# A change to a kernel

A Trainium2 kernel in Tile. Each change is traced through the code before it is run; then its result is given, and at the end why.

## The reference

~~~python
import jax, jax.numpy as jnp
from jax import lax
import numpy as np
D_MODEL = 2048
BATCH = 1
SEQ = 256
DEPTH = 2
N_A = DEPTH // 2
N_B = DEPTH - N_A
MIX_W = D_MODEL
MEM_HEADS = 4
MEM_HEAD_DIM = 128
MEM_W = MEM_HEADS * MEM_HEAD_DIM
CHUNK = 128
G_HEADS = 12
G_DIM = 128
G_W = G_HEADS * G_DIM
MLA_HEADS = 12
NOPE_DIM = 128
ROPE_DIM = 64
V_DIM = 128
Q_RANK = 512
KV_RANK = 512
Q_BLOCK = 128
ROPE_THETA = 10000.0
D_FF = 5632
CONV_W = 3
EPS = 1e-6
kernel_name = "yoco_gmlp_mla_memxattn_convffn"
def rmsnorm(x, g):
    x32 = x.astype(jnp.float32)
    y = x32 * lax.rsqrt(jnp.mean(x32 * x32, axis=-1, keepdims=True) + EPS)
    return (y * g.astype(jnp.float32)).astype(x.dtype)
def rope_tables(positions, dtype):
    inv = 1.0 / (ROPE_THETA ** (jnp.arange(0, ROPE_DIM, 2, dtype=jnp.float32) / ROPE_DIM))
    ang = positions.astype(jnp.float32)[..., None] * inv
    return jnp.cos(ang).astype(dtype), jnp.sin(ang).astype(dtype)
def apply_rope(x, cos, sin):
    x1, x2 = jnp.split(x, 2, axis=-1)
    return jnp.concatenate([x1 * cos - x2 * sin, x2 * cos + x1 * sin], axis=-1)
def spatial_gating(z_u, z_v, g_v, w_sp, b_sp):
    B, S, _ = z_u.shape
    u = jax.nn.gelu(z_u, approximate=False)
    v = rmsnorm(jax.nn.gelu(z_v, approximate=False), g_v)
    vb = v.reshape(B, S // CHUNK, CHUNK, G_HEADS, G_DIM)
    w = w_sp * jnp.tril(jnp.ones((CHUNK, CHUNK), w_sp.dtype))
    sv = jnp.einsum('gts,bnsgc->bntgc', w, vb) + b_sp.T[None, None, :, :, None]
    return u * sv.reshape(B, S, G_W)
def mla_attention(q_lat, g_q_lat, w_uq, w_uk, w_uv, c_kv, k_rope, cos, sin):
    B, S, _ = q_lat.shape
    q = (rmsnorm(q_lat, g_q_lat) @ w_uq).reshape(B, S, MLA_HEADS, NOPE_DIM + ROPE_DIM)
    q_nope = q[..., :NOPE_DIM]
    q_rope = apply_rope(q[..., NOPE_DIM:], cos[:, :, None, :], sin[:, :, None, :])
    n_blk = S // Q_BLOCK
    scale = (NOPE_DIM + ROPE_DIM) ** -0.5
    k_pos = jnp.arange(S)
    def to_blocks(t):
        return jnp.moveaxis(t.reshape(B, n_blk, Q_BLOCK, *t.shape[2:]), 1, 0)
    def block(args):
        qn, qr, i = args
        qa = jnp.einsum('bqhn,rhn->bqhr', qn, w_uk)
        s = (jnp.einsum('bqhr,bkr->bhqk', qa, c_kv)
             + jnp.einsum('bqhp,bkp->bhqk', qr, k_rope)).astype(jnp.float32) * scale
        q_pos = i * Q_BLOCK + jnp.arange(Q_BLOCK)
        s = jnp.where(k_pos[None, :] <= q_pos[:, None], s, -jnp.inf)
        p = jax.nn.softmax(s, axis=-1).astype(c_kv.dtype)
        o_lat = jnp.einsum('bhqk,bkr->bqhr', p, c_kv)
        return jnp.einsum('bqhr,rhv->bqhv', o_lat, w_uv)
    o = lax.map(block, (to_blocks(q_nope), to_blocks(q_rope), jnp.arange(n_blk)))
    return jnp.moveaxis(o, 0, 1).reshape(B, S, MLA_HEADS * V_DIM)
def memory_attention(q_m, mem, g_mem, w_mem_kv):
    B, S, _ = q_m.shape
    M = mem.shape[1]
    q = q_m.reshape(B, S, MEM_HEADS, MEM_HEAD_DIM)
    kv = rmsnorm(mem, g_mem) @ w_mem_kv
    k = kv[..., :MEM_W].reshape(B, M, MEM_HEADS, MEM_HEAD_DIM)
    v = kv[..., MEM_W:].reshape(B, M, MEM_HEADS, MEM_HEAD_DIM)
    s = jnp.einsum('bshd,bmhd->bhsm', q, k).astype(jnp.float32) * (MEM_HEAD_DIM ** -0.5)
    p = jax.nn.softmax(s, axis=-1).astype(v.dtype)
    return jnp.einsum('bhsm,bmhd->bshd', p, v).reshape(B, S, MEM_W)
def conv_ffn(h, w_up, cw, cb, w_down):
    S = h.shape[1]
    a = h @ w_up
    ap = jnp.pad(a, ((0, 0), (CONV_W - 1, 0), (0, 0)))
    c = sum(ap[:, k:k + S] * cw[k] for k in range(CONV_W)) + cb
    gate, val = c[..., :D_FF], c[..., D_FF:]
    return (jax.nn.silu(gate) * val) @ w_down
def setup_inputs(seed: int = 0) -> dict:
    key = jax.random.key(seed)
    ks = jax.random.split(key, 26)
    def nrm(k, shape, scale):
        return jax.random.normal(k, shape, jnp.float32) * scale
    def gain(k, shape):
        return 1.0 + 0.05 * jax.random.normal(k, shape, jnp.float32)
    D = D_MODEL
    return {
        "x": nrm(ks[0], (BATCH, SEQ, D), 1.0),
        "mem": nrm(ks[1], (BATCH, 256, D), 1.0),
        "positions": (jnp.arange(SEQ, dtype=jnp.int32)[None, :]
                      + jax.random.randint(ks[2], (BATCH, 1), 0, 1024, dtype=jnp.int32)),
        "g_mix": gain(ks[3], (DEPTH, D)),
        "g_ffn": gain(ks[4], (DEPTH, D)),
        "g_final": gain(ks[5], (D,)),
        "w_in_a": nrm(ks[6], (N_A, D, 2 * G_W + MEM_W), D ** -0.5),
        "g_v": gain(ks[7], (N_A, G_W)),
        "w_sp": nrm(ks[8], (N_A, G_HEADS, CHUNK, CHUNK), CHUNK ** -0.5),
        "b_sp": 1.0 + 0.1 * jax.random.normal(ks[9], (N_A, G_HEADS, CHUNK), jnp.float32),
        "g_kv": gain(ks[10], (D,)),
        "w_kv_a": nrm(ks[11], (D, KV_RANK + ROPE_DIM), D ** -0.5),
        "g_kv_lat": gain(ks[12], (KV_RANK,)),
        "w_in_b": nrm(ks[13], (N_B, D, Q_RANK + MEM_W), D ** -0.5),
        "g_q_lat": gain(ks[14], (N_B, Q_RANK)),
        "w_uq": nrm(ks[15], (N_B, Q_RANK, MLA_HEADS * (NOPE_DIM + ROPE_DIM)), Q_RANK ** -0.5),
        "w_uk": nrm(ks[16], (N_B, KV_RANK, MLA_HEADS, NOPE_DIM), KV_RANK ** -0.5),
        "w_uv": nrm(ks[17], (N_B, KV_RANK, MLA_HEADS, V_DIM), KV_RANK ** -0.5),
        "g_mem": gain(ks[18], (DEPTH, D)),
        "w_mem_kv": nrm(ks[19], (DEPTH, D, 2 * MEM_W), D ** -0.5),
        "w_out": nrm(ks[20], (DEPTH, MIX_W, D), MIX_W ** -0.5),
        "w_ffn_up": nrm(ks[21], (DEPTH, D, 2 * D_FF), D ** -0.5),
        "conv_w": nrm(ks[22], (DEPTH, CONV_W, 2 * D_FF), CONV_W ** -0.5),
        "conv_b": nrm(ks[23], (DEPTH, 2 * D_FF), 0.01),
        "w_ffn_down": nrm(ks[24], (DEPTH, D_FF, D), D_FF ** -0.5),
    }
def reference(x, mem, positions, g_mix, g_ffn, g_final, w_in_a, g_v, w_sp, b_sp,
              g_kv, w_kv_a, g_kv_lat, w_in_b, g_q_lat, w_uq, w_uk, w_uv,
              g_mem, w_mem_kv, w_out, w_ffn_up, conv_w, conv_b, w_ffn_down):
    cos, sin = rope_tables(positions, x.dtype)
    c_kv = None
    k_rope = None
    for l in range(DEPTH):
        if l == N_A:
            kv = rmsnorm(x, g_kv) @ w_kv_a
            c_kv = rmsnorm(kv[..., :KV_RANK], g_kv_lat)
            k_rope = apply_rope(kv[..., KV_RANK:], cos, sin)
        h = rmsnorm(x, g_mix[l])
        if l < N_A:
            z = h @ w_in_a[l]
            main = spatial_gating(z[..., :G_W], z[..., G_W:2 * G_W], g_v[l], w_sp[l], b_sp[l])
            q_m = z[..., 2 * G_W:]
        else:
            j = l - N_A
            z = h @ w_in_b[j]
            main = mla_attention(z[..., :Q_RANK], g_q_lat[j], w_uq[j], w_uk[j], w_uv[j],
                                 c_kv, k_rope, cos, sin)
            q_m = z[..., Q_RANK:]
        mo = memory_attention(q_m, mem, g_mem[l], w_mem_kv[l])
        x = x + jnp.concatenate([main, mo], axis=-1) @ w_out[l]
        x = x + conv_ffn(rmsnorm(x, g_ffn[l]), w_ffn_up[l], conv_w[l], conv_b[l], w_ffn_down[l])
    return rmsnorm(x, g_final)
_drawn_inputs = setup_inputs
def setup_inputs(seed=0):
    import zlib
    import numpy as np
    out = dict(_drawn_inputs(seed))
    spreads = {}
    factors = {'g_v': 3.061,
     'g_kv': 5.241,
     'g_kv_lat': 5.228,
     'g_q_lat': 8.0,
     'g_mem': 8.0,
     'conv_b': 6.249}
    for name, (base, spread) in spreads.items():
        noise = np.random.default_rng([zlib.crc32(name.encode()), seed]).standard_normal(out[name].shape)
        drawn = base * np.exp(spread * noise) if base else spread * noise
        out[name] = __import__('jax').numpy.asarray(drawn.astype(out[name].dtype))
    for name, factor in factors.items():
        out[name] = (out[name] * factor).astype(out[name].dtype)
    return out
~~~

## The kernel

This version passes the check below. Parts that the changes do not touch are left out, as marked.

~~~python
import math
from contextlib import ExitStack, nullcontext
import concourse.bass as bass
import concourse.tile as tile
from concourse import mybir
from concourse.masks import make_identity
F32 = mybir.dt.float32
F32R = mybir.dt.float32r
I32 = mybir.dt.int32
BF16 = mybir.dt.bfloat16
AF = mybir.ActivationFunctionType
ALU = mybir.AluOpType
AX = mybir.AxisListType
P = 128
D = 2048
S = 256
NB = D // P
GH = 12
GW = GH * 128
MH = 4
MW = 512
FF = 5632
FB = FF // P
QR = 512
KR = 512
ROPE = 64
HALF = ROPE // 2
THETA = 10000.0
# ... lines 29 to 36 stand in the diff
    for _ in range(count):
        e = math.floor(math.log2(rest)) if rest > 0 else 0
        q = 2.0 ** (e - bits + 1)
        p = math.floor(rest / q) * q
        pieces.append(p)
        rest -= p
        if rest <= 0:
            break
    return pieces
def two_pi_pieces(scale, bits, count):
    from fractions import Fraction
    digits = Fraction(
        "6.283185307179586476925286766559005768394338798750211641949889184615632812572417997256069650684234136"
# ... lines 50 to 52 left out
    for _ in range(count):
# ... lines 54 to 63 left out
class Kernel:
# ... lines 65 to 73 left out
    def uid(self, s):
        self.n += 1
        return f"{s}_{self.n}"
    def psum(self, dt=F32):
        return self.ps.tile([P, 512], dt, tag="ps", name=self.uid("ps"))
    def tmp(self, pool, shape, tag, bufs=2, dt=F32):
        return pool.tile(shape, dt, tag=tag, name=self.uid(tag), bufs=bufs)
    def split_tile(self, tag, moves=False):
        w = self.wp.tile([P, 1088], F32R, tag=tag, name=self.uid(tag), bufs=4 if tag == "whi" else 5)
        return w[:, :1024] if moves else w[:, 19 : 19 + 1024]
    def chunk(self, src, nk, ncol, gains=None, heads=None, moves=False):
        nc, n = self.nc, nk * ncol
# ... lines 86 to 92 stand in the diff
                o = lambda x: view(x)[:, :, 2 * c0 : 2 * c1].rearrange("p k (h c) -> p k h c", h=2)
                nc.scalar.activation(o(hi), s[:, :, :, c0:c1], AF.Copy)
                nc.vector.tensor_tensor(o(lo), s[:, :, :, c0:c1], o(hi).bitcast(F32), ALU.subtract)
            return view(hi), view(lo)
        if gains is None:
            nc.scalar.activation(hi[:, :n], raw[:, :n], AF.Copy)
            nc.vector.tensor_tensor(lo[:, :n], raw[:, :n], hi[:, :n].bitcast(F32), ALU.subtract)
        else:
            for k in range(nk):
                s = slice(k * ncol, (k + 1) * ncol)
                nc.scalar.activation(hi[:, s], raw[:, s], AF.Copy, scale=gains[k])
                nc.vector.scalar_tensor_tensor(
                    lo[:, s], raw[:, s], gains[k], hi[:, s].bitcast(F32), ALU.mult, ALU.subtract
                )
        return view(hi), view(lo)
    def stacked(self, src, nk, ncol, gains):
        nc, n = self.nc, nk * ncol
        raw, full = (self.wp.tile([P, 1024], F32, tag="raw", name=self.uid("raw"), bufs=4) for _ in range(2))
        nc.sync.dma_start(out=raw[:, :n].rearrange("p (k c) -> p k c", k=nk), in_=src)
        v3 = lambda x: x[:, :n].rearrange("p (k c) -> p k c", k=nk)
        g3 = gains.rearrange("p (k a) -> p k a", a=1).to_broadcast([P, nk, ncol])
        nc.vector.tensor_tensor(v3(full), v3(raw), g3, ALU.mult)
        blocks = []
        for i, tag in enumerate(("whi", "wlo")):
# ... lines 117 to 123 left out
    def rows(self, w, c0, ncol):
# ... lines 125 to 133 left out
    def gemm_fm(self, src, kbs, nblk, rhs, evict, nk=2, gain=None, hooks={}):
        accs = [self.psum() for _ in range(nblk)]
        chunks = list(range(0, len(kbs), nk))
        def split(c):
            g = None if gain is None else [gain(kbs[c + i]) for i in range(nk)]
            hi, lo = self.chunk(src(kbs[c], nk), nk, nblk * P, g)
# ... lines 140 to 146 left out
        for n, c in enumerate(chunks):
            self.mm_fm(split(c))
            for f in hooks.get(n, ()):
                f()
        for b in range(nblk):
            evict(b, accs[b])
# ... lines 153 to 158 left out
    def gemm_tm(self, src, nkb, ncol, lhs, evict, nk=2, gain=None, hooks={}, late=0):
        accs = [self.psum() for _ in range(2)]
        nch = nkb // nk
        order = lambda *engines: self.tc.manual_schedule(engines=set(engines)) if late else nullcontext()
        ET = mybir.EngineType
        def half(c, tb, hi, lo, cols=slice(0, ncol)):
            for i in range(nk):
                k = c * nk + i
                self.mm_tm(accs[tb][:, cols], lhs(k), tb, hi[:, i, cols], lo[:, i, cols], k == 0, k == nkb - 1)
        kept = []
        with order(ET.PE):
            for c in range(nch):
                g = None if gain is None else [gain(c * nk + i) for i in range(nk)]
                hi, lo = self.chunk(src(c * nk, nk), nk, ncol, g, moves=True)
                half(c, 0, hi, lo)
                if c < nch - late:
# ... lines 175 to 177 left out
                for f in hooks.get(c, ()):
                    f()
            with order(ET.DVE, ET.Activation):
                if late:
                    evict(0, accs[0])
                for c, hi, lo in kept[:-1]:
                    half(c, 1, hi, lo)
                if late:
                    c, hi, lo = kept[-1]
                    half(c, 1, hi, lo, slice(0, ncol // 2))
                    evict(1, accs[1], 0)
                    rest, cols = self.psum(), slice(ncol // 2, ncol)
                    for i in range(nk):
                        self.mm_tm(rest[:, cols], lhs(c * nk + i), 1, hi[:, i, cols], lo[:, i, cols], i == 0, i == nk - 1)
                    evict(1, rest, 1)
                if not late:
                    evict(0, accs[0])
                    evict(1, accs[1])
# ... lines 196 to 208 left out
    def rstd(self, out, sums, n, pool, tag):
# ... lines 210 to 214 left out
        nc.vector.tensor_scalar(v, sums, 1.0 / n, EPS, ALU.mult, ALU.add)
# ... lines 216 to 219 left out
        nc.vector.scalar_tensor_tensor(out, q, 1.5, r, ALU.add, ALU.mult)
# ... lines 221 to 224 left out
    def square_add(self, ssum, x, first, pool):
# ... lines 226 to 228 left out
        else:
            q = self.tmp(pool, [P, S], "sq", 2)
            nc.gpsimd.tensor_tensor(q, x, x, ALU.mult)
            nc.gpsimd.tensor_tensor(ssum, ssum, q, ALU.add)
    def constants(self):
# ... lines 234 to 241 left out
        self.ng = 0
# ... lines 243 to 257 left out
    def gain_load(self, names, queue):
        t = self.t
        raw = self.tmp(self.gp, [P, P], "graw", 2)
        r = 0
        for name in names:
            src = t[name] if len(t[name].shape) == 1 else t[name].rearrange("l d -> (l d)")
            src = src.rearrange("(k p) -> k p", p=P)
            n = src.shape[0]
            queue.dma_start(out=raw[r : r + n, :], in_=src)
            self.g[name] = self.ng + r
            r += n
        return raw, r
    def gain_turn(self, rows):
        nc, (raw, r) = self.nc, rows
        acc = self.psum()
        nc.tensor.transpose(acc[:, :r], raw[:r, :], self.ident[:r, :r])
        nc.vector.tensor_copy(self.gT[:, self.ng : self.ng + r], acc[:, :r])
        self.ng += r
    def conv_consts(self, l):
# ... lines 277 to 279 left out
        for j in range(4):
            cr = self.tmp(self.gp, [nf, P], "craw", 4)
            src = t["conv_w"][l, j] if j < 3 else t["conv_b"][l]
            self.tc.keep_in_program_order(nc.sync.dma_start(out=cr, in_=src.rearrange("(k p) -> k p", p=P)))
# ... lines 284 to 288 left out
    def rope_angles(self, rt):
# ... lines 290 to 299 left out
        for i, v in enumerate(INV_FREQ):
# ... lines 301 to 306 left out
        for scale, pieces in ((4096.0, two_pi_pieces(4096, 7, 9)), (1.0, two_pi_pieces(1, 10, 5))):
            nc.vector.tensor_scalar(k, ang, 1.0 / (2 * math.pi * scale), magic, ALU.mult, ALU.add)
            nc.vector.tensor_scalar(k, k, magic, None, ALU.subtract)
            for p in pieces:
                nc.vector.scalar_tensor_tensor(ang, k, -p, ang, ALU.mult, ALU.add)
        nc.vector.tensor_scalar(ang, ang, 3.1415925, -3.1415925, ALU.min, ALU.max)
        cos, sin = (self.tmp(rt, [P, S], "u", 2).rearrange("p (a j d) -> p a j d", a=2, j=4) for _ in range(2))
# ... lines 314 to 316 left out
        for j in range(4):
            nc.vector.tensor_scalar(cos[:, :, j, :], k, -2.0, 1.0, ALU.mult, ALU.add)
# ... lines 319 to 321 left out
    def rope_tables(self):
# ... lines 323 to 326 left out
        for i, x in enumerate(self.rope):
# ... lines 328 to 331 left out
    def block_load(self, src, raw, m):
        s = src[32 * m : 32 * (m + 1), :].rearrange("i (k q j) -> q i k j", q=4, j=32)
        for q in range(4):
            self.tc.keep_in_program_order(self.nc.sync.dma_start(out=raw[32 * q : 32 * (q + 1), m], in_=s[q]))
# ... lines 336 to 344 left out
    def token_squares(self, tok, part, j, pool):
        for tb in range(2):
            junk = self.tmp(pool, [P, 512], "junk", 2)
            ins = self.nc.scalar.activation(
                junk, tok[:, tb, j * 512 : (j + 1) * 512], AF.Square, accum_out=part[:, tb, j : j + 1]
            )
            self.tc.keep_in_program_order(ins)
    def token_rstd(self, part, pool, rt):
        sums = self.tmp(pool, [P, 2], "sums", 1)
        self.nc.vector.tensor_reduce(sums, part, AX.X, ALU.add)
        self.rstd(rt, sums, D, self.cp, "rt")
# ... lines 356 to 363 left out
    def start(self):
        nc, t, tc = self.nc, self.t, self.tc
        self.x = self.ap.tile([P, NB, S], F32, tag="xT", name="xT")
        self.xhl = self.halves()
        mhl = self.ap.tile([P, NB, 512], F32R, tag="big", name=self.uid("memhl"))
        keep = lambda pool, tag, i: pool.tile([P, MH * S + 32 * i], F32, tag=f"{tag}{i}", name=self.uid(tag))[:, : MH * S]
        self.kT = [keep(pool, "kT", i).rearrange("p (h s) -> p h s", h=MH) for i, pool in enumerate((self.mk, self.cp))]
        self.mv = [keep(pool, "mv", i).rearrange("p (a c) -> p a c", a=2) for i, pool in enumerate((self.mk, self.cp))]
# ... lines 372 to 374 left out
        with tc.tile_pool(name="st", bufs=1) as st:
# ... lines 376 to 386 left out
            keep = tc.keep_in_program_order
            def xturn(m):
                keep(nc.vector.transpose(out=self.x[:, :, 32 * m : 32 * (m + 1)], in_=xraw[:, m]))
            def xput(k):
                sq = xsum if k == 0 else self.tmp(st, [P, 512], "junk", 2).rearrange("p (k s) -> p k s", k=2)
                keep(nc.scalar.activation(sq, self.x[:, k : k + 2, :], AF.Square))
                if k:
                    keep(nc.vector.tensor_tensor(xsum, xsum, sq, ALU.add))
                for j in (k, k + 1):
                    for ins in self.split_gain(self.xhl[j], self.x[:, j, :], self.gain("g_mix", j)):
                        keep(ins)
                if k == NB - 2:
                    nc.vector.tensor_tensor(self.ssum, xsum[:, 0], xsum[:, 1], ALU.add)
# ... lines 400 to 408 left out
            def idle(n):
                acc = self.psum()
                for _ in range(n):
                    nc.tensor.matmul(acc[:, :P], self.ones, self.ones, start=True, stop=True)
            def first_keys(evict):
                src = self.rows(t["w_mem_kv"][0], 0, MW)
                mem = t["mem"][0].rearrange("(a p) c -> p a c", p=P)
                accs = [self.psum() for _ in range(MH)]
                chunks = []
                def tokens(k0, k1):
                    c = slice(k0 * P, k1 * P)
                    nc.sync.dma_start(out=mtok[:, :, c], in_=mem[:, :, c])
                def weights(n=2):
                    raw = self.wp.tile([P, 1024], F32, tag="raw", name=self.uid("raw"), bufs=4)
                    for i in range(0, 2, n):
                        view = raw[:, i * MW : (i + n) * MW].rearrange("p (k c) -> p k c", k=n)
                        nc.sync.dma_start(out=view, in_=src(2 * len(chunks) + i, n))
                    chunks.append([raw])
                def split(k):
# ... lines 428 to 430 left out
                    raw, hi, lo = ch
                    nc.scalar.activation(hi[:, c], raw[:, c], AF.Copy, scale=g)
                    nc.vector.scalar_tensor_tensor(lo[:, c], raw[:, c], g, hi[:, c].bitcast(F32), ALU.mult, ALU.subtract)
                def products(k):
                    _, hi, lo = chunks[k // 2]
                    for n, (w, x) in enumerate(((hi, mhl[:, k, :S]), (lo, mhl[:, k, :S]), (hi, mhl[:, k, S:]))):
                        for b, acc in enumerate(accs):
# ... lines 438 to 444 left out
                tokens(0, 2)
                weights(1)
                tokens(2, 4)
# ... lines 448 to 450 left out
                tokens(4, 8)
# ... lines 452 to 458 left out
                for k in range(NB):
# ... lines 460 to 462 left out
                    if k in (0, 2):
                        tokens(2 * k + 8, 2 * k + 12)
# ... lines 465 to 470 left out
                for b, acc in enumerate(accs):
                    evict(b, acc)
            hooks = [
# ... lines 474 to 488 left out
            for l in range(2):
# ... lines 490 to 501 left out
                with tc.manual_schedule(engines={ET.Activation, ET.DVE, ET.PE, ET.SP}) if l == 0 else nullcontext():
                    if l == 0:
                        first_keys(ek)
                    else:
                        self.gemm_fm(self.rows(w, 0, MW), list(range(NB)), MH, m, ek, gain=g, hooks=hooks[2])
                with tc.manual_schedule(engines={ET.SP}) if l == 0 else nullcontext():
                    self.gemm_tm(self.rows(w, MW, MW), NB, MW, m, ev, gain=g, hooks=hooks[2 * l + 1])
# ... lines 509 to 523 left out
    def memory_scores(self, parts, pool):
        nc = self.nc
        acc = self.psum()
        k, q, _ = parts
# ... lines 528 to 563 left out
    def add_residual(self, j, acc):
        nc, x = self.nc, self.x
        nc.vector.tensor_tensor(x[:, j, :], acc[:, :S], x[:, j, :], ALU.add)
    def halves(self):
        tiles = [self.ap.tile([P, NB // 2, 512], F32R, tag=f"xhl{i}", name=self.uid("xhl")) for i in range(2)]
        self.hl_tiles = tiles
        return [tiles[k // (NB // 2)][:, k % (NB // 2), :] for k in range(NB)]
    def new_hl(self):
        self.xhl = self.halves()
        self.ssum = self.tmp(self.cp, [P, S], "ssum", 2)
    def next_operand(self, j, gain):
        x = self.x[:, j, :]
        if gain is None:
# ... lines 577 to 580 left out
    def w_out(self, l, hl, order, hooks={}, done=lambda: None):
        def group(g):
            def evict(b, acc):
# ... lines 584 to 587 left out
            src = self.rows(self.t["w_out"][l], g * 512, 512)
            self.gemm_fm(src, order, 4, lambda k: hl[:, k, :], evict, hooks=hooks if g == 0 else {})
# ... lines 590 to 593 left out
    def behind(self, ins):
        engine = ins.ins.engine
        if engine in self.chain:
            order = mybir.DependencyInfo(mybir.DependencyClass.NoSync, mybir.DependencyReason.DATA)
            self.tc.add_manual_dep(ins.ins, self.chain[engine], order, reason="behind")
        self.chain[engine] = ins.ins.name
        return ins
    def parts(self, w, hi, lo):
        self.behind(self.nc.scalar.activation(hi, w, AF.Copy))
        self.behind(self.nc.vector.tensor_tensor(lo, w, hi.bitcast(F32), ALU.subtract))
    def plain_pair(self, raws):
        out = []
        for raw in raws:
# ... lines 607 to 633 stand in the diff
        left, right = slice(0, 512), slice(512, 1024)
        todo = {n: 0 for n in acc}
        for k in order:
            for n in ("m1", "m5", "m6", "m7", "e00", "e01", "e10") if k in fast else names[1]:
                todo[n] += 1 if k in fast else 2
        total = dict(todo)
        def three(n, x, w, out=None, ends=None):
            (xh, xl), (wh, wl) = x, w
            start, stop = (todo[n] == total[n], todo[n] == 1) if ends is None else ends
            todo[n] -= 1
            o = acc[n] if out is None else out
            mm(o, xh, wh, start=start, stop=False)
            mm(o, xh, wl, start=False, stop=False)
            mm(o, xl, wh, start=False, stop=stop)
        def plain(k, ws, tb, half, **kw):
            cols = (left, right)[half]
            for i, (wh, wl) in enumerate(ws):
                three(f"e{tb}{half}", lhs(2 * k + i, tb), (wh[:, cols], wl[:, cols]), **kw)
        kept = []
        last_fast = [k for k in order if k in fast][-1:]
# ... lines 654 to 670 stand in the diff
            else:
                ws = self.plain_pair(raws)
                if n < len(order) - late:
                    for tb in range(2):
                        for half in range(2):
                            plain(k, ws, tb, half)
                else:
                    kept.append((k, ws))
            for f in hooks.get(n, ()):
                f()
        if not late:
            for tb in range(2):
                for half in range(2):
                    evict(tb, half, acc[f"e{tb}{half}"])
            return
        ET = mybir.EngineType
        with self.tc.manual_schedule(engines={ET.PE, ET.DVE, ET.Activation}):
            for half in range(2):
                for k, ws in kept:
                    plain(k, ws, 0, half)
                evict(0, half, acc[f"e0{half}"])
            for k, ws in kept:
                plain(k, ws, 1, 0)
            evict(1, 0, acc["e10"], meanwhile=lambda: finish(0))
# ... lines 695 to 698 left out
            for i, (wh, wl) in enumerate(ws):
                three("e11", lhs(2 * k + i, 1), (wh[:, 512:768], wl[:, 512:768]), out=e[:, :256], ends=(False, i == 1))
            evict(1, 1, e, 0)
            for i, (wh, wl) in enumerate(ws):
                three("e11", lhs(2 * k + i, 1), (wh[:, 768:], wl[:, 768:]), out=rest[:, 256:], ends=(i == 0, i == 1))
            evict(1, 1, rest, 1)
            finish(1)
    def ffn(self, l, to_tokens, tokens):
# ... lines 707 to 710 left out
        up, down = t["w_ffn_up"][l], t["w_ffn_down"][l]
        with self.tc.tile_pool(name=self.uid("ff"), bufs=1) as fp:
            g0 = 0
            for part, ng in enumerate(FF_GROUPS):
                h = self.ap.tile([P, NB * 512], F32R, tag="big", name=self.uid("h"))
                last = part == len(FF_GROUPS) - 1
                phases = FF_FAST[ng]
                fast = phases[0][0]
                parts7, o = {}, 0
                for k in fast:
                    n = 896 if k in phases[1][0] else 1024
                    parts7[k] = h[:, o : o + 2 * n].rearrange("p (s q) -> p s q", s=2)
                    o += 2 * n
                places = [h[:, i : i + 1024] for i in range(o, NB * 512 - 1023, 1024)]
                plain = {}
                for k in range(2 * ng):
                    if k not in fast:
                        plain[k] = places.pop(0) if places else tokens.place()
                block = lambda b: plain[b // 2][:, b % 2 * 512 : (b % 2 + 1) * 512]
                def conv(b, acc):
                    a = self.scaled(self.tmp(fp, [P, S], "a", 2), acc, rb)
                    c = self.tmp(fp, [P, S], "c", 3)
                    w = lambda j: self.cT[:, l, j, b : b + 1]
                    nc.scalar.activation(c, a, AF.Identity, scale=w(2), bias=w(3))
# ... lines 735 to 740 stand in the diff
                    def eg(b, acc):
                        c = conv(4 * g + b, acc)
                        nc.scalar.activation(gate[:, b, :], c, AF.Silu)
                    def ev(b, acc):
                        c = conv(FB + 4 * g + b, acc)
                        tt = nc.vector.tensor_tensor
                        n = 4 * (g - g0) + b
                        if n // 2 not in fast:
                            hv = self.tmp(fp, [P, S], "hv", 2)
                            tt(hv, gate[:, b, :], c, ALU.mult)
                            self.split(block(n), hv)
                            return
                        if n % 2 == 0:
                            quarters["src"] = tokens.quarters()
                            o = quarters["src"].rearrange("p (q c) -> p q c", c=P)[:, 0:8:7, :]
                            halves = lambda x: x.rearrange("p (q c) -> p q c", c=P)
                            tt(o, halves(gate[:, b, :]), halves(c), ALU.mult)
                            return
                        src = quarters["src"]
                        q = lambda i, m=1: src[:, i * P : (i + m) * P]
                        tt(q(1, 2), gate[:, b, :], c, ALU.mult)
                        s4 = src.rearrange("p (q c) -> p q c", c=P)
                        tt(s4[:, 3:5, :], s4[:, 7:8, :].to_broadcast([P, 2, P]), s4[:, 0:4:2, :], ALU.subtract)
                        tt(q(5), q(0), q(4), ALU.subtract)
                        tt(q(6), q(1), q(5), ALU.subtract)
                        d = parts7[n // 2]
                        w = src[:, : d.shape[2]]
                        nc.scalar.activation(d[:, 0], w, AF.Copy)
# ... lines 769 to 781 stand in the diff
                    if k // 2 in parts7:
                        return rhs(k // 2, ((0, 7), (1, 2))[k % 2][tb])
                    x = block(k)
                    return x[:, tb * P : (tb + 1) * P], x[:, S + tb * P : S + (tb + 1) * P]
                self.chain = {}
# ... lines 787 to 793 stand in the diff
    def x_rstd(self):
        self.rstd_bc(self.rb, self.ssum, D)
        acc = self.psum()
        for tb in range(2):
            self.nc.tensor.matmul(acc[:, tb : tb + 1], self.ssum[:, tb * P : (tb + 1) * P], self.ones[:, :1], start=True, stop=True)
        self.rstd(self.rt, acc[:, :2], D, self.cp, "rt")
    def layer_a(self):
        nc, t, tc = self.nc, self.t, self.tc
        w, xhl, rt, rb = t["w_in_a"][0], self.xhl, self.rt, self.rb
        x = lambda k: xhl[k]
        ks = list(range(NB))
        with ExitStack() as ctx:
            la = ctx.enter_context(tc.tile_pool(name="la", bufs=1))
# ... lines 807 to 809 left out
            slots = lambda: la.tile([P, 3136], F32R, tag="slots", name=self.uid("slots"), bufs=1)
# ... lines 811 to 813 left out
            def spatial_load():
                nc.sync.dma_start(out=bb, in_=t["b_sp"][0].rearrange("(o g) t -> o g t", o=1).to_broadcast([P, GH, P]))
                raw = self.ap.tile([P, NB * 512], F32, tag="big", name=self.uid("wsp"))
                spatial["raw"] = raw[:, :GW].rearrange("p (g s) -> p g s", g=GH)
                blocks = t["w_sp"][0].rearrange("g (m i) (q j) -> q i g m j", i=32, j=32)
                for q in range(4):
                    o = raw[32 * q : 32 * (q + 1), :GW].rearrange("i (b j) -> i b j", j=32)
                    nc.sync.dma_start(out=o, in_=blocks[q].rearrange("i g m j -> i (g m) j"))
            def spatial_turn(g):
                w4 = wT[:, g : g + 4, :]
                k3 = self.keep.rearrange("p (g s) -> p g s", g=1).to_broadcast([P, 4, P])
                nc.vector.transpose(out=w4, in_=spatial["raw"][:, g : g + 4, :])
# ... lines 826 to 828 left out
            for c in range(3):
# ... lines 830 to 833 left out
                self.gemm_tm(self.rows(w, GW + c * 512, 512), NB, 512, x, evz, hooks=zhooks[c])
            vt = la.tile([P, 2], F32, name="vt")
            vr = la.tile([P, 2], F32, name="vr")
            nc.vector.tensor_reduce(vt, vs, AX.X, ALU.add)
# ... lines 838 to 840 left out
            def gates(g0):
                for g in range(g0, g0 + 3):
# ... lines 843 to 846 left out
                    for n in range(2):
                        nc.vector.scalar_tensor_tensor(
                            vn[:, n, cols], acc[:, n * P : (n + 1) * P], self.gain("g_v", g), bb[:, g, :], ALU.mult, ALU.add
# ... lines 850 to 852 left out
            hooks = {5 + i: [lambda i=i: gates(3 * i)] for i in range(3)}
            self.gemm_fm(self.rows(w, 2 * GW, MW), ks, MH, x, eq, hooks=hooks)
            hl = self.ap.tile([P, NB, 512], F32R, tag="big", name=self.uid("mainhl"))
# ... lines 856 to 866 left out
            for c in range(3):
# ... lines 868 to 875 left out
                hooks = {}
                if c < 2:
                    h = 2 * c
                    hooks = {
# ... lines 880 to 887 left out
                self.gemm_fm(self.rows(w, c * 512, 512), ks, 4, x, eu, hooks=hooks)
            self.w_out(0, hl, [12, 13, 14, 15] + list(range(12)))
    def layer_b(self):
# ... lines 891 to 899 left out
        with tc.tile_pool(name="lb", bufs=1) as lb:
# ... lines 901 to 905 left out
            lt = ctx.enter_context(tc.tile_pool(name="lt", bufs=1))
# ... lines 907 to 911 left out
            for h in range(2):
                for a in range(2):
                    for n in range(2):
                        nc.gpsimd.tensor_tensor(b5[:, n, h, a, :], i4[:, 0, (a + n) % 2, :], i4[:, 1, (a + n) % 2, :], ALU.add)
            def latent(name):
                lat = lt.tile([P, 4, S], F32, name=name)
                sums = lt.tile([P, S], F32, name=name + "s")
                def evict(b, acc):
                    self.scaled(lat[:, b, :], acc, rb)
                    self.square_add(sums, lat[:, b, :], b == 0, self.cp)
                def finish(dst, n, gain):
                    r = self.tmp(lt, [P, S], "lr", 2)
                    self.rstd_bc(r, sums, n)
# ... lines 925 to 927 left out
                return evict, finish
# ... lines 929 to 938 left out
            hooks = self.pending | {4: [lambda: self.rstd_bc(rb, ssum, D)]}
            self.gemm_fm(self.rows(wkv, 0, KR), ks, 4, x, ek, gain=gk, hooks=hooks)
            eq, fq = latent("ql")
            self.gemm_fm(self.rows(w, 0, QR), ks, 4, x, eq, gain=gm, hooks={4: [lambda: fk(chl, KR, "g_kv_lat")]})
            ks2 = lt.tile([P, S], F32, name="kr")
            acc = self.psum()
            for k, wb in enumerate(self.stacked(self.rows(wkv, KR, ROPE)(0, NB), NB, ROPE, self.gain("g_kv", 0, NB))):
# ... lines 946 to 948 left out
            def rotate_key():
# ... lines 950 to 956 left out
                for j in range(2):
                    r = slice(j * ROPE, (j + 1) * ROPE)
                    nc.gpsimd.tensor_tensor(kr[r, j, :], m[r, :], n[r, :], ALU.add)
# ... lines 960 to 963 left out
            hooks = {6: [rotate_key], 4: [lambda: fq(qhl, QR, "g_q_lat")]}
            self.gemm_fm(self.rows(w, QR, MW), ks, MH, x, em, gain=gm, hooks=hooks)
            hl = self.ap.tile([P, NB, 512], F32R, tag="big", name=self.uid("mainhl"))
# ... lines 967 to 971 left out
            def values(c):
# ... lines 973 to 977 left out
                self.gemm_tm(self.rows(wuv, c * 512, 512), 4, 512, lambda k: chl[:, k, :], ev)
            wuq = t["w_uq"][0]
            wuk = t["w_uk"][0].rearrange("r h n -> r (h n)")
            HD = 128 + ROPE
            scale = HD ** -0.5
            qn, qr, kn, pa, pm = {}, {}, {}, {}, {}
            def queries(pr):
                accs = [self.psum() for _ in range(3)]
                src = self.rows(wuq, pr * 2 * HD, 2 * HD)
                for c in range(0, 4, 2):
                    hi, lo = self.chunk(src(c, 2), 2, 2 * HD, heads=128)
                    jobs = []
                    for j, a in enumerate(accs):
# ... lines 991 to 996 left out
            def keys(pr):
# ... lines 998 to 1000 left out
                self.gemm_fm(self.rows(wuk, pr * 256, 256), list(range(4)), 2, lambda k: chl[:, k, :], ev, nk=4)
# ... lines 1002 to 1011 left out
            def scores(pr):
                bank = [self.psum() for _ in range(2)]
# ... lines 1014 to 1022 left out
            def softmax(h, sc):
# ... lines 1024 to 1027 left out
                for qb in range(2):
                    nc.vector.tensor_tensor_reduce(
                        out=p[:, part[qb]], in0=sc[qb], in1=self.mask[:, (1 - qb) * P :], scale=1.0, scalar=-3.0e38,
                        op0=ALU.add, op1=ALU.max, accum_out=mx[:, qb : qb + 1],
# ... lines 1032 to 1088 left out
            pairs = (2 * n - 4, 2 * n - 3), (2 * n - 2, 2 * n - 1)
            calls = lambda f, pair: [lambda h=h: f(h) for h in pair]
            hooks = {
                0: [lambda: scores(n - 1)] + calls(turn, pairs[0]),
                2: calls(attend, pairs[0]),
                3: calls(turn, pairs[1]),
                5: calls(attend, pairs[1]),
            }
            self.w_out(1, hl, [12, 13, 14, 15] + list(range(12)), hooks, ctx.close)
    def run(self):
        nc, tc, t = self.nc, self.tc, self.t
        self.constants()
        with tc.tile_pool(name="mk", bufs=1) as self.mk:
            self.start()
            self.layer_a()
        with tc.tile_pool(name="mid", bufs=1) as mid:
            Inner(self, mid).ffn(0)
        self.layer_b()
        with tc.tile_pool(name="fin", bufs=1) as fin:
            Last(self, fin).ffn(1)
class Tokens:
    places = ("hx0", 0), ("hx1", 0), ("hx2", 0)
    def __init__(self, kernel, pool):
        self.k, self.nc, self.pool = kernel, kernel.nc, pool
        self.xt = pool.tile([P, 2, D], F32, name="xt")
        self.held = [self.hold(tag) for tag, _ in self.places]
        for tag, (owner, n) in [(t, h) for (t, _), h in zip(self.places, self.held)] + [("src", (pool, 1024))]:
            if owner is pool:
                pool.tile([P, n], F32R, tag=tag, name=kernel.uid(tag), bufs=1)
        self.sums = pool.tile([P, 2, 5], F32, name="fsums")
# ... lines 1119 to 1125 left out
    def turn(self, r):
        k, nc = self.k, self.nc
        xs = k.tmp(self.pool, [P, 2, NB, 32], "xs", 2)
        ins = nc.vector.transpose(out=xs, in_=k.x.rearrange("p k (a r j) -> p a k r j", a=2, j=32)[:, :, :, r, :])
        k.tc.keep_in_program_order(ins)
        o = self.xt[32 * r : 32 * (r + 1)].rearrange("j a (k q i) -> j q (a k) i", q=4, i=32)
        for q in range(4):
            nc.sync.dma_start(out=o[:, q], in_=xs[32 * q : 32 * (q + 1)].rearrange("j a k i -> j (a k) i"))
    def place(self):
        (tag, o), (pool, n) = self.places[self.n % 3], self.held[self.n % 3]
        self.n += 1
        return pool.tile([P, n], F32R, tag=tag, name=self.k.uid("h" + tag), bufs=1)[:, o : o + 1024]
    def quarters(self):
        return self.k.tmp(self.pool, [P, 1024], "src", 1)
    def begin(self, ph, last):
        self.ph, self.last = ph, last
        if ph == 0:
            self.staged = self.k.ap.tile([P, 2, 4, 512], F32, tag="xT", name=self.k.uid("staged"))
        return {}
    def between(self, accs):
        for i, acc in enumerate(accs):
            self.nc.scalar.activation(self.staged[:, self.ph, i, :], acc, AF.Copy)
        self.waiting.append(self.ph)
    def combine(self, ph):
        xt, m = self.xt, self.staged[:, ph]
        tt = lambda *a: self.k.tc.keep_in_program_order(self.nc.vector.tensor_tensor(*a))
        n1, n2 = (slice((2 * ph + i) * 512, (2 * ph + i + 1) * 512) for i in range(2))
        tt(m[:, 2], m[:, 2], m[:, 0], ALU.subtract)
        tt(m[:, 3], m[:, 3], m[:, 2], ALU.add)
        tt(xt[:, 0, n1], xt[:, 0, n1], m[:, 0], ALU.add)
        tt(xt[:, 1, n1], xt[:, 1, n1], m[:, 3], ALU.subtract)
        tt(xt[:, :, n2], xt[:, :, n2], m[:, 1:2].to_broadcast([P, 2, 512]), ALU.add)
        tt(xt[:, :, n2], xt[:, :, n2], m[:, 2:4], ALU.add)
    def deferred(self):
        waiting, self.waiting = self.waiting, []
        return {2 + 3 * i: [lambda ph=ph: self.combine(ph)] for i, ph in enumerate(waiting)}
    def added(self, tb, half, acc, c0=0, n=512):
        j = 2 * self.ph + half
        o = self.xt[:, tb, j * 512 + c0 : j * 512 + c0 + n]
        self.nc.vector.tensor_tensor(o, acc[:, c0 : c0 + n], o, ALU.add)
        if self.last and self.ph == 0 and half == 0 and tb == 0:
            for ph in self.waiting:
                self.combine(ph)
            self.waiting = []
        return j, o
    def finish(self, tb):
# ... lines 1172 to 1174 left out
class Inner(Tokens):
    def begin(self, ph, last):
        super().begin(ph, last)
        return {"hooks": {n: [lambda n=n: self.turned(2 * n - 2)] for n in range(1, 5)}} if last and ph else {}
    def evict(self, tb, half, acc):
        j, o = self.added(tb, half, acc)
        if self.last:
            junk = self.quarters()[:, :512]
            self.nc.scalar.activation(junk, o, AF.Square, accum_out=self.sums[:, tb, j : j + 1])
    def turned(self, k0):
        k, nc = self.k, self.nc
        if k0 == 0:
            k.new_hl()
            k.x = k.ap.tile([P, NB, S], F32, tag="xT", name=k.uid("xT"))
# ... lines 1189 to 1195 left out
    def done(self):
        k, nc = self.k, self.nc
        total = self.sums[:, :, 4]
        def squares():
            nc.vector.tensor_reduce(total, self.sums[:, :, :4], AX.X, ALU.add)
# ... lines 1201 to 1204 left out
class Last(Tokens):
# ... lines 1206 to 1211 left out
    def begin(self, ph, last):
        super().begin(ph, last)
        if not last:
            return {}
        if ph:
            return {"late": 2}
        self.gb = self.k.ap.tile([P, 2 * D], F32, tag="xhl0", name="gb")[:, :D]
        return {"late_gains": self.gains}
    def gains(self, n):
        c = slice(512 * n, 512 * (n + 1))
        g = self.k.t["g_final"].rearrange("(o d) -> o d", o=1)[:, c].to_broadcast([P, 512])
        self.k.behind(self.nc.sync.dma_start(out=self.gb[:, c], in_=g))
    def evict(self, tb, half, acc, piece=None, meanwhile=lambda: None):
        k, nc, xt, sums = self.k, self.nc, self.xt, self.sums
        c0, n = (0, 512) if piece is None else (256 * piece, 256)
# ... lines 1227 to 1233 left out
        if piece == 1:
            nc.vector.tensor_tensor_reduce(
                out=junk[:, :n], in0=o, in1=o, scale=-0.5 / D, scalar=one(part), op0=ALU.mult, op1=ALU.add, accum_out=one(v)
            )
        else:
            nc.scalar.activation(junk[:, :n], o, AF.Square, accum_out=sums[:, tb, j : j + 1])
# ... lines 1240 to 1244 left out
        if j == 2:
            nc.vector.tensor_reduce(one(part), sums[:, tb, 0:3], AX.X, ALU.add)
            nc.vector.tensor_scalar(one(part), one(part), -0.5 / D, -0.5 * EPS, ALU.mult, ALU.add)
# ... lines 1248 to 1250 left out
        if j == 3:
            if piece != 1:
                total = one(part) if piece == 0 else one(v)
                nc.vector.tensor_scalar(total, sums[:, tb, 3:4], -0.5 / D, one(part), ALU.mult, ALU.add)
# ... lines 1255 to 1259 left out
            nc.vector.scalar_tensor_tensor(one(r), one(q), 1.5, one(r), ALU.add, ALU.mult)
    def finish(self, tb):
        nc, y, rows, r = self.nc, self.xt[:, tb, :], slice(tb * P, (tb + 1) * P), self.r[:, tb : tb + 1]
# ... lines 1263 to 1266 left out
        for a in (0, 512):
            nc.sync.dma_start(out=self.k.out[0, rows, a : a + 512], in_=y[:, a : a + 512])
        (nc.scalar if tb else nc.sync).dma_start(out=self.k.out[0, rows, 1024:], in_=y[:, 1024:])
# ... lines 1270 to 1289 left out
~~~

## The check

Each version is built for the chip and then run in the instruction-level simulator with its race detector on. The run must end, and the outputs must be finite and agree with the reference within bounds. A version can fail by a data race, a semaphore race, a deadlock, NaN or inf, wrong values, a read of memory that it has not written, or a refusal by the build. The simulator fills memory that was never written with NaN and refuses most reads of bytes that still belong to an earlier tile. Tile gives a tile its slot at its first write; tiles of one tag take their slots in the order in which the code first writes them, while other ready work may be reordered; a deadlock over slots is found when the kernel is built.

## Change 1, to the kernel above

~~~diff
--- before.py
+++ after.py
@@ -29,8 +29,8 @@
 EPS = 1e-6
 FF_GROUPS = (4, 4, 3)
 FF_FAST = {
-    4: (((2, 3, 4), (0, 1, 5, 2, 6, 3, 7, 4)), ((2, 3, 4), (0, 1, 2, 5, 3, 6, 7, 4))),
-    3: (((1, 2), (0, 3, 1, 4, 5, 2)), ((), (0, 1, 2, 3, 4, 5))),
+    4: (((2, 3, 4, 6), (0, 1, 2, 5, 3, 7, 4, 6)), ((2, 3, 4, 6), (0, 2, 1, 3, 5, 4, 7, 6))),
+    3: (((1, 2, 4), (0, 3, 1, 5, 2, 4)), ((), (0, 1, 2, 3, 4, 5))),
 }
 def exact_pieces(value, bits, count):
     pieces, rest = [], value
@@ -86,7 +86,7 @@
         raw = self.wp.tile([P, 1024], F32, tag="raw", name=self.uid("raw"), bufs=4)
         hi, lo = self.split_tile("whi", moves), self.split_tile("wlo", moves)
         view = lambda x: x[:, :n].rearrange("p (k c) -> p k c", k=nk)
-        nc.sync.dma_start(out=view(raw), in_=src)
+        self.last_raw = nc.sync.dma_start(out=view(raw), in_=src).ins.name
         if heads is not None:
             s = view(raw).rearrange("p k (h c) -> p k h c", h=2)
             for c0, c1 in ((0, heads), (heads, ncol // 2)):
@@ -607,27 +607,58 @@
             out.append((self.split_tile("whi", True), self.split_tile("wlo", True)))
             self.parts(raw, *out[-1])
         return out
-    def fast_pair(self, raws, pool):
+    def early_sums(self, dn, pairs, pool):
+        order = mybir.DependencyInfo(mybir.DependencyClass.NoSync, mybir.DependencyReason.DATA)
+        add = lambda o, a, b: self.tc.keep_in_program_order(self.nc.vector.tensor_tensor(o, a, b, ALU.add))
+        sums, b12 = {}, {}
+        def load(out, in_):
+            ins = self.nc.sync.dma_start(out=out, in_=in_)
+            self.tc.add_manual_dep(ins.ins, self.last_raw, order, reason="behind")
+        def loads(k):
+            if not sums:
+                tile = self.ap.tile([P, 2, 2, 1024], F32, tag="xT", name=self.uid("sums"))
+                for i, m in enumerate(pairs):
+                    sums[m] = tile[:, i, 0], tile[:, i, 1]
+            t13, t24 = sums[k]
+            rows = [dn[(2 * k + i) * P : (2 * k + i + 1) * P] for i in range(2)]
+            b12[k] = self.tmp(pool, [P, 1024], "xs", 2)
+            load(out=t13[:, :512], in_=rows[0][:, :512])
+            load(out=b12[k][:, :512], in_=rows[0][:, 512:1024])
+            load(out=t13[:, 512:], in_=rows[1][:, 512:1024])
+            load(out=t24[:, :512], in_=rows[1][:, 512:1024])
+            load(out=t24[:, 512:], in_=rows[1][:, :512])
+        def adds(k):
+            t13, t24 = sums[k]
+            halves = t13.rearrange("p (a c) -> p a c", a=2)
+            add(halves, halves, b12[k][:, None, :512].to_broadcast([P, 2, 512]))
+            add(t24[:, :512], t24[:, :512], t13[:, :512])
+            add(t24[:, 512:], t24[:, 512:], t24[:, :512])
+        a, b = pairs
+        return sums, {0: [lambda: loads(a)], 3: [lambda: adds(a), lambda: loads(b)], 6: [lambda: adds(b)]}
+    def fast_pair(self, raws, pool, sums):
         left, right = slice(0, 512), slice(512, 1024)
         x, y = raws
-        t13, t24 = [self.tmp(pool, [P, 1024], "xs", 2) for _ in range(2)]
-        add = lambda o, a, b: self.behind(self.nc.vector.tensor_tensor(o, a, b, ALU.add))
-        add(t13[:, left], x[:, left], x[:, right])
-        add(t13[:, right], x[:, right], y[:, right])
-        add(t24[:, left], t13[:, left], y[:, right])
-        add(t24[:, right], t24[:, left], y[:, left])
+        if sums is None:
+            t13, t24 = [self.tmp(pool, [P, 1024], "xs", 2) for _ in range(2)]
+            add = lambda o, a, b: self.behind(self.nc.vector.tensor_tensor(o, a, b, ALU.add))
+            add(t13[:, left], x[:, left], x[:, right])
+            add(t13[:, right], x[:, right], y[:, right])
+            add(t24[:, left], t13[:, left], y[:, right])
+            add(t24[:, right], t24[:, left], y[:, left])
+        else:
+            t13, t24 = sums
         def halves(w):
             hi, lo = self.split_tile("whi", True), self.split_tile("wlo", True)
             self.parts(w, hi, lo)
             return [(hi[:, c], lo[:, c]) for c in (left, right)]
         b21, b22 = halves(y)
+        t2, t4 = halves(t24)
+        t1, t3 = halves(t13)
         one = self.tmp(pool, [P, 1024], "src", 1, F32R)
         b11 = one[:, left], one[:, right]
         self.parts(x[:, left], *b11)
-        t2, t4 = halves(t24)
-        t1, t3 = halves(t13)
         return b21, b22, t4, t2, t1, t3, b11
-    def down_phase(self, dn, col, order, fast, lhs, rhs, pool, fp, between, evict, finish, late=0, late_gains=None, hooks={}):
+    def down_phase(self, dn, col, order, fast, lhs, rhs, pool, fp, between, evict, finish, late=0, late_gains=None, hooks={}, sums={}):
         mm = self.nc.tensor.matmul
         names = ("m1", "m5", "m6", "m7"), ("e00", "e01", "e10", "e11")
         acc = {n: self.psum() for group in (names[::-1] if fast else names[1:]) for n in group}
@@ -654,17 +685,18 @@
         for n, k in enumerate(order):
             raws = []
             for i in range(2):
-                if k in fast and (col or k != fast[0]):
+                if fast and n % 3 == (2 if col else 1) and n > 1:
                     raw = self.tmp(fp, [P, 1024], "gate", 2)
                 else:
                     raw = self.wp.tile([P, 1024], F32, tag="raw", name=self.uid("raw"), bufs=4)
-                self.behind(self.nc.sync.dma_start(out=raw, in_=dn[(2 * k + i) * P : (2 * k + i + 1) * P, col : col + 1024]))
+                c = 512 if k in sums and i == 0 else 1024
+                self.behind(self.nc.sync.dma_start(out=raw[:, :c], in_=dn[(2 * k + i) * P : (2 * k + i + 1) * P, col : col + c]))
                 raws.append(raw)
             if late_gains is not None and 2 <= n:
                 late_gains(n - 2)
             if k in fast:
                 names7 = "e00", "e01", "e10", "m6", "m5", "m7", "m1"
-                for name, q, w in zip(names7, (1, 6, 2, 5, 4, 3, 0), self.fast_pair(raws, pool)):
+                for name, q, w in zip(names7, (1, 6, 2, 5, 4, 3, 0), self.fast_pair(raws, pool, sums.get(k))):
                     three(name, rhs(k, q), w)
                 if k in last_fast:
                     between([acc[m] for m in names[0]])
@@ -735,6 +767,8 @@
                     nc.vector.scalar_tensor_tensor(c[:, 1:], a[:, : S - 1], w(1), c[:, 1:], ALU.mult, ALU.add)
                     nc.vector.scalar_tensor_tensor(c[:, 2:], a[:, : S - 2], w(0), c[:, 2:], ALU.mult, ALU.add)
                     return c
+                dn = down[g0 * 512 : (g0 + ng) * 512]
+                sums, sum_hooks = self.early_sums(dn, [k for k in phases[0][1] if k in fast][:2], tokens.pool)
                 quarters = {}
                 for g in range(g0, g0 + ng):
                     gate = self.tmp(fp, [P, 4, S], "gate", 2)
@@ -769,13 +803,14 @@
                         tt(d[:, 1], w, d[:, 0].bitcast(F32), ALU.subtract)
                     ks = list(range(NB))
                     hooks_g, hooks_v = dict(first) if g == 0 else {}, {}
+                    if g == g0 + ng - 1:
+                        hooks_g = sum_hooks
                     if g == 1:
                         hooks_v = to_tokens
                     if part and g == g0:
                         hooks_g = tokens.deferred()
                     self.gemm_fm(self.rows(up, g * 512, 512), ks, 4, lambda k: xhl[k], eg, hooks=hooks_g)
                     self.gemm_fm(self.rows(up, FF + g * 512, 512), ks, 4, lambda k: xhl[k], ev, hooks=hooks_v)
-                dn = down[g0 * 512 : (g0 + ng) * 512]
                 g0 += ng
                 rhs = lambda k, q: tuple(parts7[k][:, i, q * P : (q + 1) * P] for i in range(2))
                 def lhs(k, tb):
@@ -787,7 +822,7 @@
                 for ph in range(2):
                     extra = tokens.begin(ph, last)
                     self.down_phase(
-                        dn, 1024 * ph, phases[ph][1], phases[ph][0], lhs, rhs, tokens.pool, fp, tokens.between, tokens.evict, tokens.finish, **extra
+                        dn, 1024 * ph, phases[ph][1], phases[ph][0], lhs, rhs, tokens.pool, fp, tokens.between, tokens.evict, tokens.finish, sums={} if ph else sums, **extra
                     )
                 if last:
                     tokens.done()
~~~

### Trace

1. Hunks in order.
 - `FF_FAST`: fast sets grow to (2,3,4,6) and (1,2,4), with new orders; affects `h`, the `hx*` places and the accumulation counts.
 - `chunk`: records `self.last_raw`, the name of the raw DMA.
 - `early_sums`: new; tag "xT" in `self.ap` (16 KiB per partition), tag "xs", SP loads and DVE adds.
 - `fast_pair`: takes ready sums; the write to "src" moves after the t24 and t13 splits.
 - `down_phase`: the "gate" raws are chosen by position; the first raw of a `sums` key is loaded at 512 columns only.
 - `ffn`: `dn` moves up, `sum_hooks` go to the last gate gemm of a part, and `sums` goes to phase 0.

2. Room in `h`. For ng=4 all four fast keys are in `phases[1][0]`, so n=896 and o=4·1792=7168. `range(7168, 7169, 1024)` gives one place. Plain keys are 0,1,5,7, so three `tokens.place()` calls fill hx0, hx1, hx2 in `Inner`, the same number as before. For ng=3 the second fast set is empty, so n=1024 and o=6144. The range gives 6144 and 7168, and plain 0,3,5 need one place. It is call number 6 over the parts, so `6 % 3` is hx0 in `Inner`. Every slice ends at or below 8192.

3. Do the places now alias live data? In part 1 of `Inner`, k=1 takes hx0, whose part 0 tile is read through phase 1 of part 0. The new first write is in `ev` at g=4, coded after those reads. In part 0 the first place is now written at g=0 (k=1) instead of g=2 (k=5). `hold` and the body of `Last` before `begin` are left out, so another owner of those slots cannot be examined. The printed code shows no reader of a hx tag that comes later.

4. Operand indices. `lhs` uses quarters 0 and 7 when a `parts7` key runs as plain; that happens only for ng=3 in phase 1, where n=1024 holds eight quarters. The fast phases use q 0..6, and 896 columns hold seven. `ev` writes `d.shape[2]` columns, so every read quarter is written.

5. Does "xT" have a free slot when `loads(a)` runs? In part 0 the hook sits at g=3, trip 0. The previous holder is `k.x`, read by `turn` through `hooks_v` at g=1, coded earlier. In parts 1 and 2 the holder is `staged`, read by `combine` in `deferred()` at g==g0, trips 2 and 5 of eight. The last group is g=7 or g=10 against g0=4 or 8, so the combines come first and neither hook set overwrites the other. Afterwards `begin(0)` names a new `staged`, whose first write is `between` at the last fast key: n=7 (k=6) or n=5 (k=4). The sums are read at k=2,3 (n=2,4) or k=1,2 (n=2,4), earlier in code. The first-write order on the tag is sums, `staged`, next sums: no cycle even with one slot.

6. Are the sums the right ones? t13 is loaded with x_left | y_right, b12 with x_right, t24 with y_right | y_left. The adds give t13 = x_left+x_right | y_right+x_right; t24 left = y_right + t13 left; t24 right = y_left + t24 left. These match the four old adds. Column base 0 matches phase 0, and phase 1 gets `sums={}`. `dn` is computed with the same g0, which is advanced only after the loop. The dictionary is filled by hooks before `sums.get(k)` is reached, since a gate gemm has trips 0..7 and the hooks are at 0, 3, 6.

7. Partial writes. b12 is [P,1024], yet only `:512` is written and only `:512` is read. For a sums key, x is written in `raw[:, :512]`; `fast_pair` reads `x[:, left]` and all of y. `k in sums` is false for the third and fourth fast keys, which therefore get 1024 columns before their `x[:, right]` read. No unwritten column is touched.

8. Could "xs" lock up? It has two slots. b12 of a and b use them; both are released by `adds`. Then each fast key without sums takes t13 and t24, whose readers precede the next pair's first write in the `behind` chain. The t24 tile's writer waits for nothing later.

9. The "src" move: `one` is now written last. Its slot waits for the previous m1 product, whose operands all precede it. One `fast_pair` takes three whi and three wlo tiles of 4 and 5, so all can be written before its products. The return order is unchanged and still pairs with `names7`, whose m1 is last.

10. "gate" raws: phase 0 uses n=4 and, in a four-group, n=7; phase 1 of a four-group uses n=2 and n=5. Two tiles per trip fill two slots. At n=4 the holders are the last two `gate` tiles, read by `ev` already; at n=7 the n=4 pair has been split by `parts`. The SP chain waits only on earlier work. Other trips use "raw", four slots, two per trip. Shapes are 1024 floats in both.

11. PSUM: `total` counts fast keys once and plain keys twice, so start and stop fall on first and last product with the new sets. Each phase still opens with plain k=0, writing the e accumulators first, as `names[::-1]` names them, and m after. Each accumulator has its own 512-column tile, one bank, as the Trainium skill limits an output; eight open groups therefore clear no other's has_written bits. `between` still fires at the final trip of a fast phase.

12. Ordering of the new DMAs: the manual edge is NoSync, but both ends are SP issues and carry no data to each other. The adds need the loaded bytes; Tile tracks those tiles and adds the semaphore waits. The Trainium skill says one DMA's issue does not complete another, and nothing relies on it here.

13. Legality: the DVE add is in place with identical output and first input, and a zero-step broadcast second input in SBUF, all starting at partition 0. `b12[k][:, None, :512]` uses a None index; such an index is known for an access pattern, and on a tile it is the least proven form. The names `self.last_raw`, `tokens.pool` and `dn` all exist before use.

14. Values: a fourth fast key adds a few more sums in fp32 with hi/lo splits, a rounding-level change.

15. Weighing: no printed line yields a fault. The riskiest access is the early write of "xT"; it is closed by `hooks_g = tokens.deferred()` at g==g0, and by `turn` at g==1. What remains open is the left-out `hold` code and the None index. The forecast is a pass.

Verdict before the run: it passes the check (chance of passing: 79 in 100).

### Result

The version passed the check.

## Why change 1 passed

A near version gave wrong values:

~~~text
output 0 (1, 256, 2048): relative error 2.498e-01 (under 2e-2 is asked for); farthest at (0, 130, 141): 0.17797820270061493 for 2.2430853843688965
~~~

From that version to this one:

~~~diff
--- before.py
+++ after.py
@@ -87,5 +87,5 @@
         hi, lo = self.split_tile("whi", moves), self.split_tile("wlo", moves)
         view = lambda x: x[:, :n].rearrange("p (k c) -> p k c", k=nk)
-        nc.sync.dma_start(out=view(raw), in_=src)
+        self.last_raw = nc.sync.dma_start(out=view(raw), in_=src).ins.name
         if heads is not None:
             s = view(raw).rearrange("p k (h c) -> p k h c", h=2)
@@ -609,7 +609,10 @@
         return out
     def early_sums(self, dn, pairs, pool):
-        load = self.nc.sync.dma_start
+        order = mybir.DependencyInfo(mybir.DependencyClass.NoSync, mybir.DependencyReason.DATA)
         add = lambda o, a, b: self.tc.keep_in_program_order(self.nc.vector.tensor_tensor(o, a, b, ALU.add))
         sums, b12 = {}, {}
+        def load(out, in_):
+            ins = self.nc.sync.dma_start(out=out, in_=in_)
+            self.tc.add_manual_dep(ins.ins, self.last_raw, order, reason="behind")
         def loads(k):
             if not sums:
@@ -631,9 +634,6 @@
             add(t24[:, :512], t24[:, :512], t13[:, :512])
             add(t24[:, 512:], t24[:, 512:], t24[:, :512])
-        hooks = {}
-        for i, k in enumerate(pairs):
-            hooks[3 * i] = [lambda k=k: loads(k)]
-            hooks[3 * i + 3] = [lambda k=k: adds(k)] + ([lambda k=pairs[i + 1]: loads(k)] if i + 1 < len(pairs) else [])
-        return sums, hooks
+        a, b = pairs
+        return sums, {0: [lambda: loads(a)], 3: [lambda: adds(a), lambda: loads(b)], 6: [lambda: adds(b)]}
     def fast_pair(self, raws, pool, sums):
         left, right = slice(0, 512), slice(512, 1024)
~~~

Each early sum must be loaded, added and then read, once per key. The returned literal keeps this: `3: [lambda: adds(a), lambda: loads(b)]` and `6: [lambda: adds(b)]`. `gemm_fm` runs trips 0 to 7, so all hooks fire before phase 0 calls `sums.get(k)`.

The near version built the dictionary in a loop. For i=0 it set `hooks[3]` to `adds(a)` and `loads(b)`. For i=1, `hooks[3 * i] = [lambda k=k: loads(k)]` assigned key 3 again, so `adds(a)` vanished; `loads(b)` and `adds(b)` still ran.

The first pair then kept its bare loads: t13 held x_left | y_right, not x_left+x_right | y_right+x_right, and t24 held y_right | y_left. All of it was written, so the result was finite and wrong in every part, which fits the message's relative error of 2.498e-01. The rule is Python's: assigning a dictionary key replaces its list.

The other differing lines only order SP issues with a NoSync edge. They change no operand, so they likely had no part in the error; no run of a version with only one of the two edits is shown.

On a chip. No chip run of this version is shown, and a pass in the simulator leaves that open.

The trace in hindsight. The forecast was right. Step 6 decided it: it matched t13 and t24 to the four old adds and placed the hooks at 0, 3, 6. It did not show that key 3 holds both `adds(a)` and `loads(b)`, which is what the near version lost. The pass settles step 13's doubt about the None index for the build and simulator. Steps 3 and 5 rested partly on left-out lines (`hold`, the `to_tokens` hooks).

To carry over. When work is hung on numbered hooks and one slot must carry both the end of one item and the start of the next, list the final contents of every key and check that each load and each add appears exactly once before its reader.
